# A change to a kernel

A Trainium2 kernel in Tile. Each change is traced through the code before it is run; then its result is given, and at the end why.

## The inputs

From the reference program:

~~~python
D_MODEL = 1024
BATCH = 1
SEQ = 512
DEPTH = 1
HG_HEADS = 8
HG_DK = 128
HG_DV = D_MODEL // HG_HEADS
HG_CHUNK = 64
RET_HEADS = 8
RET_DV = D_MODEL // RET_HEADS
RET_DK = RET_DV // 2
RET_CHUNK = 128
ROPE_BASE = 10000.0
EPS = 1e-6
HG_Q = HG_HEADS * HG_DK
HG_V = HG_HEADS * HG_DV
RET_Q = RET_HEADS * RET_DK
RET_V = RET_HEADS * RET_DV
SPLITS = [HG_Q, HG_Q, HG_V, HG_V, RET_Q, RET_Q, RET_V, RET_V, D_MODEL, D_MODEL]
D_IN = sum(SPLITS)
DEPTH_2 = 2
N_A_LAYERS = DEPTH_2 // 2
N_B_LAYERS = DEPTH_2 - N_A_LAYERS
CONV_WIDTH = 31
HEAD_DIM = 64
N_HEADS = D_MODEL // HEAD_DIM
N_KV_HEADS = N_HEADS // 4
GROUP = N_HEADS // N_KV_HEADS
WINDOW = 128
BLOCK = 128
N_BUCKETS = 32
MAX_DISTANCE = 128
D_FF = -(-8 * D_MODEL // (3 * 256)) * 256
NEG_INF = -1e30
_drawn_inputs = setup_inputs
def setup_inputs(seed=0):
    out = dict(first_inputs(seed))
    for name, value in second_inputs(seed + 1).items():
        if name != "x":
            out[name + "_2"] = value
    return out
def setup_inputs(seed=0):
    import zlib
    import numpy as np
    out = dict(_drawn_inputs(seed))
    spreads = {}
    factors = {'norm_g': 3.268,
     'b_ada': 3.12,
     'hg_lb_logits': 7.003,
     'hg_norm_g': 8.0,
     'ret_norm_g': 8.0,
     'conv_b_pw1_2': 3.627,
     'conv_ln_b_2': 3.868,
     'norm_kv_2': 4.274,
     'sinks_2': 8.0}
    for name, (base, spread) in spreads.items():
        noise = np.random.default_rng([zlib.crc32(name.encode()), seed]).standard_normal(out[name].shape)
        drawn = base * np.exp(spread * noise) if base else spread * noise
        out[name] = __import__('jax').numpy.asarray(drawn.astype(out[name].dtype))
    for name, factor in factors.items():
        out[name] = (out[name] * factor).astype(out[name].dtype)
    return out
~~~

## The kernel

This version passes the check below. Parts that the changes do not touch are left out, as marked.

~~~python
from contextlib import ExitStack
import numpy as np
import concourse.bass as bass
import concourse.tile as tile
from concourse import mybir
from concourse._compat import with_exitstack
F32 = mybir.dt.float32
F32R = mybir.dt.float32r
U8 = mybir.dt.uint8
AF = mybir.ActivationFunctionType
ALU = mybir.AluOpType
AX = mybir.AxisListType
PSUM = bass.MemoryType.PSUM
DRAM = bass.MemoryType.DRAM
P = 128
S = 512
D = 1024
NT = S // P
KD = D // P
EPS = 1e-6
NEG = -1e30
DFF = 2816
KF = DFF // P
TAPS = 31
AHEAD = 300
ON_VECTOR = (1, 2, 4)
ON_POOL = (0, 3)
SHARED = {4: 24}
HG_RATE = 0.5
RET_RATE = 0.6
BKT = 384
def _constants():
# ... lines 33 to 45 left out
    c["cs"] = np.stack([np.tile(np.cos(ang).astype(f32), (4, 1)),
                        np.tile(np.sin(ang).astype(f32), (4, 1))], 1)
# ... lines 48 to 66 left out
def block_kernel(ctx: ExitStack, tc, a, out):
    nc = tc.nc
    sb = ctx.enter_context(tc.tile_pool(name="sb", bufs=1))
    psp = ctx.enter_context(tc.tile_pool(name="psp", bufs=1, space=PSUM))
    drp = ctx.enter_context(tc.tile_pool(name="drp", bufs=1, space=DRAM))
    V, A, G, T = nc.vector, nc.scalar, nc.gpsimd, nc.tensor
    mult, add, sub = ALU.mult, ALU.add, ALU.subtract
    ctx.enter_context(tc.manual_schedule(engines={mybir.EngineType.PE}))
    def const(name, shape, dt=F32):
        return sb.tile(shape, dt, name=name, tag=name)
    def big(name, dt=F32, shape=None):
        return sb.tile(shape or [P, 4096], dt, name=name, tag="big", bufs=7)
    def scr(name, shape=(P, 512), dt=F32):
        return sb.tile(list(shape), dt, name=name, tag="scr", bufs=7)
    def mid(name, shape=(P, 1024), dt=F32):
        return sb.tile(list(shape), dt, name=name, tag="mid", bufs=6)
    def small(name, n, dt=F32):
        return sb.tile([P, n], dt, name=name, tag="small", bufs=24)
    def mm_ps(name="mm"):
        return psp.tile([P, 512], F32, name=name, tag="mm", bufs=4)
    def aux_ps(name="aux"):
        return psp.tile([P, 512], F32, name=name, tag="aux", bufs=4)
    w_in, w_out = a["w_in"][0], a["w_out"][0]
    w_pw1, w_pw2 = a["conv_w_pw1_2"][0], a["conv_w_pw2_2"][0]
    w_kv, w_q, w_o = a["w_kv_2"], a["w_q_2"][0], a["w_o_2"][0]
    plan = []
    def plan_fm(w, c0):
        plan.append((w, 0, KD, [(c0, P)], None))
    def plan_pair(w, cols, perm):
        for k0 in range(0, KD, 4):
            plan.append((w, k0, 4, cols, perm))
    def plan_tm(w, nk, c0, n=512, k_off=0):
        ch = 1024 // n
        for k0 in range(0, nk, ch):
            plan.append((w, k_off + k0, min(ch, nk - k0), [(c0, n)], None))
    def perm_rot():
        def src(z):
            return lambda t: t.rearrange("p k (h z i) -> p k h z i", h=4, z=2)[:, :, :, z, :]
        def dst(z):
            return lambda t: t.rearrange("p k (z h i) -> p k z h i", h=4, z=2)[:, :, z, :, :]
        return [(src(z), dst(z)) for z in range(2)]
    def perm_q():
        def src(z):
            return lambda t: t.rearrange("p k (z i e) -> p k z i e", z=2, i=2)[:, :, z, :, :]
        def dst(z):
            return lambda t: t.rearrange("p k (i z e) -> p k i z e", z=2, i=2)[:, :, :, z, :]
        return [(src(z), dst(z)) for z in range(2)]
    FF = (8, 7, 7)
    plan_tm(w_in, KD, 2 * D)
    plan_tm(w_in, KD, 2 * D + 512)
    for g in range(4):
        for c0 in (D, D + P, 0, P):
# ... lines 119 to 122 left out
    for c0 in (5 * D, 3 * D, 7 * D, 6 * D, 8 * D):
        for cg in range(2):
            plan_tm(w_in, KD, c0 + cg * 512)
    for cg in range(2):
        plan_tm(w_out, KD, cg * 512)
    for i in range(KD):
        plan_fm(w_pw1, i * P)
        plan_fm(w_pw1, D + i * P)
    for _ in range(2):
        for cg in range(2):
            plan_tm(w_pw2, KD, cg * 512)
    def plan_ffn(l):
        base = 0
        for half in FF:
            for m in range(base, base + half):
                plan_fm(a["ffn_w_up_2"][l], m * P)
                plan_fm(a["ffn_w_up_2"][l], DFF + m * P)
            for cg in range(2):
                plan_tm(a["ffn_w_down_2"][l], half, cg * 512, k_off=base)
            base += half
    plan_ffn(0)
    plan_fm(w_kv, 0)
    plan_fm(w_kv, P)
    plan_tm(w_kv, KD, 256, 256)
    for tt in range(2):
        for ip in range(2):
            plan_pair(w_q, [(tt * 512 + ip * 128, 128), (tt * 512 + ip * 128 + 256, 128)], perm_q())
    for tt in range(2):
        for cg in range(2):
            plan_tm(w_o, 4, cg * 512, k_off=4 * tt)
    plan_ffn(1)
    def load_w(w, k0, nk, cols):
        n = sum(c for _, c in cols)
        w32 = sb.tile([P, nk, n], F32, name="w32", tag="w32", bufs=3)
        wv = w[k0 * P:(k0 + nk) * P, :].rearrange("(k p) n -> p k n", p=P)
        o = 0
        for c0, c in cols:
            nc.sync.dma_start(out=w32[:, :, o:o + c], in_=wv[:, :, c0:c0 + c])
            o += c
        return w32
    def split_w(w32, perm):
        nk, n = w32.shape[1], w32.shape[2]
        hi = sb.tile([P, nk, n], F32R, name="whi", tag="whi", bufs=3)
        lo = sb.tile([P, nk, n], F32R, name="wlo", tag="wlo", bufs=3)
        with tc.high_priority(offset=AHEAD):
            for src, dst in perm or [(lambda t: t, lambda t: t)]:
                A.activation(out=dst(hi), in_=src(w32), func=AF.Copy)
                V.tensor_tensor(out=dst(lo), in0=src(w32), in1=dst(hi).bitcast(F32), op=sub)
        return hi, lo
# ... lines 172 to 174 left out
    def load_next():
        raw.append(load_w(*plan[len(raw)][:-1]))
    def split_next():
        if len(raw) == len(loaded):
            load_next()
        loaded.append(split_w(raw[len(loaded)], plan[len(loaded)][-1]))
    def take(w, k0, c0):
        i = taken[0]
        taken[0] += 1
        while len(loaded) < min(len(plan), i + 1 + ahead[0]):
            split_next()
        p = plan[i]
        assert p[1] == k0 and p[3][0][0] == c0 and p[0].tensor.name == w.tensor.name and p[0].offset == w.offset, (i, p, k0, c0)
        return loaded[i]
    def mm3(ps, lh, ll, rh, rl, start, stop):
        T.matmul(ps, lhsT=lh, rhs=rh, start=start, stop=False)
        T.matmul(ps, lhsT=lh, rhs=rl, start=False, stop=False)
        T.matmul(ps, lhsT=ll, rhs=rh, start=False, stop=stop)
    def fm_seq(w, tiles, xT, first=0, hook=None):
        xh, xl = xT
        ws, pss = [], []
        for c0, _ in tiles[:first]:
            ws.append(take(w, 0, c0))
            pss.append(mm_ps("fm"))
        for half in range(2):
            for i in range(first):
                hs = slice(half * 256, half * 256 + 256)
                for k in range(KD):
                    mm3(pss[i][:, hs], ws[i][0][:, k, :], ws[i][1][:, k, :], xh[:, k, hs], xl[:, k, hs],
                        k == 0, k == KD - 1)
                if half:
                    tiles[i][1](pss[i])
                if hook:
                    hook(half, i)
                yield
        for c0, evac in tiles[first:]:
            wh, wl = take(w, 0, c0)
            ps = mm_ps("fm")
            for k in range(KD):
                mm3(ps, wh[:, k, :], wl[:, k, :], xh[:, k, :], xl[:, k, :], k == 0, k == KD - 1)
                if k % 2 and k < KD - 1:
                    yield
            evac(ps)
            yield
    def fm_pair(w, c0, xT, evac):
        xh, xl = xT
        ps = [mm_ps(f"pair{m}") for m in range(2)]
# ... lines 222 to 233 left out
    def tm_seq(w, nk, c0, xT, evac, n=512, k_off=0, tail=1, hook=None, toks=range(NT)):
        xh, xl = xT
        ch = 1024 // n
        chunks = [(k0, min(ch, nk - k0)) for k0 in range(0, nk, ch)]
        ps = {t: mm_ps(f"tm{t}") for t in toks}
        def one(t, k0, k, wt):
            ts = slice(t * P, (t + 1) * P)
            mm3(ps[t][:, :n], xh[:, k0 + k, ts], xl[:, k0 + k, ts], wt[0][:, k, :], wt[1][:, k, :],
                k0 + k == 0, k0 + k == nk - 1)
        for k0, kk in chunks[:-tail]:
            wt = take(w, k_off + k0, c0)
            for k in range(kk):
                for t in toks:
                    one(t, k0, k, wt)
                    if t == 1:
                        yield
                yield
        wts = [take(w, k_off + k0, c0) for k0, _ in chunks[-tail:]]
        for t in toks:
            for (k0, kk), wt in zip(chunks[-tail:], wts):
                for k in range(kk):
                    one(t, k0, k, wt)
            evac(t, ps[t][:, :n])
            if hook:
                hook(t)
            yield
    side = []
    due = [0.0]
    def step():
        while side:
            try:
                next(side[0])
                return
            except StopIteration:
                side.pop(0)
    def go(gen, rate=0.0):
        for _ in gen:
            due[0] += rate
            while due[0] >= 1.0:
                due[0] -= 1.0
                step()
    def drain():
        while side:
            step()
    def rstd_of(ss, n, scale, name):
        r = small(name, n)
        V.tensor_scalar(out=r, in0=ss, scalar1=scale, scalar2=EPS, op0=mult, op1=add)
        G.tensor_tensor(out=r, in0=r, in1=mhalf[:, :n], op=ALU.pow)
        return r
    def sum_sq(x_t, name, parts=1):
        ss = small(name, parts)
        n = D // parts
        for i in range(parts):
            junk = scr("junk") if parts > 1 else mid("junk")
            A.activation(out=junk, in_=x_t[:, i * n:(i + 1) * n], func=AF.Square, accum_out=ss[:, i:i + 1])
        return ss
    def new_T(name):
        return big(name + "h", F32R, [P, KD, S]), big(name + "l", F32R, [P, KD, S])
    def transpose_t(src, t, dst):
        h, l = dst
        for q in range(2):
            ps = aux_ps("tr")
            for k in range(4):
                T.transpose(ps[:, k * P:(k + 1) * P], src[:, (4 * q + k) * P:(4 * q + k + 1) * P], ident)
            p3 = ps.rearrange("p (k q) -> p k q", k=4)
            hv, lv = h[:, 4 * q:4 * q + 4, t * P:(t + 1) * P], l[:, 4 * q:4 * q + 4, t * P:(t + 1) * P]
            A.activation(out=hv, in_=p3, func=AF.Copy)
            V.tensor_tensor(out=lv, in0=p3, in1=hv.bitcast(F32), op=sub)
    def transpose_k(src, k, evac):
        ps = aux_ps("tr")
        for t in range(NT):
            T.transpose(ps[:, t * P:(t + 1) * P], src[:, t, k * P:(k + 1) * P], ident)
        evac(k, ps)
    def split_plain(dst):
        h, l = dst
        def evac(k, ps):
            A.activation(out=h[:, k, :], in_=ps, func=AF.Copy)
            V.tensor_tensor(out=l[:, k, :], in0=ps, in1=h[:, k, :].bitcast(F32), op=sub)
        return evac
    def bcast_row(name, ap, n=D):
        t = sb.tile([P, n], F32, name=name, tag="row", bufs=3)
        nc.sync.dma_start(out=t, in_=bass.AP(tensor=ap.tensor, offset=ap.offset, ap=[[0, P], [1, n]]))
        return t
# ... lines 317 to 320 left out
    def ada_load(cols):
        w = big("wad", shape=[P, 8, 512])
        n = 512 // len(cols)
        for k0 in range(0, 8, 4):
            for i, c0 in enumerate(cols):
                nc.sync.dma_start(out=w[:, k0:k0 + 4, i * n:(i + 1) * n], in_=wa[:, k0:k0 + 4, c0:c0 + n])
        return w
    NF = KD // 2
# ... lines 329 to 341 left out
    mhalf = const("mhalf", [P, 32])
# ... lines 343 to 354 left out
        def finish():
            pv = aux_ps("pv")
            T.transpose(pv[:, :n], vrow[:n], ident[:n, :n])
            V.tensor_copy(vcol, pv[:, :n])
        return finish
    def col(name, i=0):
        return vecs[name][:, i:i + 1]
# ... lines 362 to 365 left out
    A.activation(out=sgc, in_=cT, func=AF.Sigmoid)
    V.tensor_tensor(out=cT, in0=cT, in1=sgc, op=mult)
# ... lines 368 to 381 left out
    V.tensor_scalar(out=bcol[:, 1, :], in0=bcol[:, 1, :], scalar1=1.0, scalar2=None, op0=add)
    hT = new_T("hT")
    vh = big("vh", shape=[P, NT, D])
    def evac_v(dst, cg):
        def ev(t, ps):
            A.activation(out=dst[:, t, cg * 512:(cg + 1) * 512], in_=ps, func=AF.Copy)
        return ev
    def ada_pe(w):
        pt = aux_ps("adat")
        for g in range(4):
            T.matmul(pt[g * 32:(g + 1) * 32, :], lhsT=cpad[:, g, :], rhs=w[:, 4 + g, :], start=True, stop=True)
        return pt
    def ada_dve(w, on_act=False):
        sv = scr("ada")
        if on_act:
            A.activation(out=sv, in_=w[:, 0, :], func=AF.Copy, scale=cT[:, 0:1])
        else:
            V.tensor_scalar(out=sv, in0=w[:, 0, :], scalar1=cT[:, 0:1], scalar2=None, op0=mult)
        for k in range(1, 4):
            V.scalar_tensor_tensor(out=sv, in0=w[:, k, :], scalar=cT[:, k:k + 1], in1=sv, op0=mult, op1=add)
        return sv
    def ada_join(pt, sv):
        V.tensor_tensor(out=sv, in0=pt, in1=sv, op=add)
        return sv
    trs, cps = {}, {}
    def h_transposes(fp):
        for k in (2 * fp, 2 * fp + 1):
            transpose_k(xn, k, lambda k, ps: trs.update({k: ps}))
    def columns(fp, part):
        ps = cps[fp] = aux_ps("adap")
        for j in range(4):
            T.matmul(ps[:, j:j + 1], lhsT=part[:, j * P:(j + 1) * P], rhs=ones[:, 0:1], start=True, stop=True)
    def scale_shift(fp):
        o = 2 * fp
        sv = scol[:, :, o:o + 2]
        V.tensor_tensor(out=sv, in0=cps[fp][:, :4].rearrange("p (s k) -> p s k", s=2), in1=bcol[:, :, o:o + 2], op=add)
        V.tensor_tensor(out=sv[:, 1, :], in0=sv[:, 1, :], in1=vecs["norm_g"][:, o:o + 2], op=mult)
    def h_first(k):
        ps = trs[k]
        t = trs[k] = scr("hs")
        A.activation(out=hT[0][:, k, :], in_=ps, func=AF.Identity, scale=scol[:, 1, k:k + 1], bias=scol[:, 0, k:k + 1])
        V.tensor_scalar(out=t, in0=ps, scalar1=scol[:, 1, k:k + 1], scalar2=scol[:, 0, k:k + 1], op0=mult, op1=add)
    def h_rest(k):
        V.tensor_tensor(out=hT[1][:, k, :], in0=trs[k], in1=hT[0][:, k, :].bitcast(F32), op=sub)
# ... lines 426 to 443 left out
        for _ in range(4):
# ... lines 445 to 455 left out
    V.tensor_tensor(out=lbm, in0=l0, in1=l1, op=ALU.max)
    V.tensor_tensor(out=lbe[:, 0:8], in0=l0, in1=lbm, op=sub)
    V.tensor_tensor(out=lbe[:, 8:16], in0=l1, in1=lbm, op=sub)
    A.activation(out=lbe, in_=lbe, func=AF.Exp)
    V.tensor_tensor(out=lbm, in0=lbe[:, 0:8], in1=lbe[:, 8:16], op=add)
    V.reciprocal(lbm, lbm)
    V.tensor_tensor(out=lb, in0=lbe[:, 0:8], in1=lbm, op=mult)
    V.tensor_scalar(out=omlb, in0=lb, scalar1=-1.0, scalar2=1.0, op0=mult, op1=add)
# ... lines 464 to 473 left out
    oA = big("oA", shape=[P, NT, D])
# ... lines 475 to 484 left out
        V.tensor_tensor(out=qt, in0=qt, in1=ft, op=mult)
# ... lines 486 to 549 left out
    for g in range(4):
        hg = big("hg", shape=[P, 4, 1024])
        def ev_f(j, g=g, hg=hg):
            def ev(ps):
                h = 2 * g + j
                js = slice(j * 512, (j + 1) * 512)
                sg = scr("sgf")
                A.activation(out=sg, in_=ps, func=AF.Sigmoid)
                V.tensor_scalar(out=hg[:, 0, js], in0=sg, scalar1=omlb[:, h:h + 1], scalar2=lb[:, h:h + 1],
                                op0=mult, op1=add)
                V.tensor_scalar(out=hg[:, 1, js], in0=hg[:, 0, js], scalar1=-1.0, scalar2=1.0, op0=mult, op1=add)
            return ev
        def ev_q(j, hg=hg):
            def ev(ps):
                sg = scr("sgq")
                A.activation(out=sg, in_=ps, func=AF.Sigmoid)
                V.tensor_tensor(out=hg[:, 2, j * 512:(j + 1) * 512], in0=ps, in1=sg, op=mult)
            return ev
# ... lines 568 to 572 left out
    qkt = big("qkt", shape=[P, 2, 2, 2, S])
    def rotate(dst):
        got = {}
        def ev(m, ps):
            x1, x2 = scr(f"rx{m}1"), scr(f"rx{m}2")
            V.tensor_tensor(out=x1, in0=ps, in1=cs[:, 0, :], op=mult)
            V.tensor_tensor(out=x2, in0=ps, in1=cs[:, 1, :], op=mult)
            got[m] = (x1, x2)
            if m == 0:
                return
            r1, r2 = scr("r1"), scr("r2")
            V.tensor_tensor(out=r1, in0=got[0][0], in1=got[1][1], op=sub)
            V.tensor_tensor(out=r2, in0=got[0][1], in1=got[1][0], op=add)
            for hh in range(4):
                for z, r in ((0, r1), (1, r2)):
                    p0 = (hh % 2) * 64 + z * 32
                    nc.sync.dma_start(out=dst[p0:p0 + 32, hh // 2, :], in_=r[hh * 32:(hh + 1) * 32, :])
        return ev
    for ni, base in ((0, 4 * D), (1, 4 * D + 512)):
# ... lines 592 to 594 left out
    for cg in range(2):
# ... lines 596 to 600 left out
        def table(hp):
            decs[hp] = mid("dec", (P, 2, 512))
            nc.gpsimd.dma_start(out=decs[hp], in_=a["decay"][:, 2 * hp:2 * hp + 2, :])
        def scores(h):
            dec = decs[h // 2][:, h % 2, :]
            qh = qkt[(h % 2) * 64:(h % 2) * 64 + 64, 0, h // 4, (h % 4) // 2, :]
            kh = qkt[(h % 2) * 64:(h % 2) * 64 + 64, 1, h // 4, (h % 4) // 2, :]
            st = [scr(f"st{i}") for i in range(3)]
            sts[h] = [st[0][:, 0:512], st[1][:, 0:384], st[2][:, 0:256], st[2][:, 256:384]]
            for j in range(4):
                n = 512 - j * P
                pa = aux_ps("rs")
                T.matmul(pa[:, :n], lhsT=kh[:, j * P:(j + 1) * P], rhs=qh[:, j * P:], start=True, stop=True)
                V.tensor_tensor(out=sts[h][j], in0=pa[:, :n], in1=dec[:, :n], op=mult)
        def outputs(h):
            po = aux_ps("ro")
            for t in range(4):
                for s in range(t + 1):
                    T.matmul(po[:, t * P:(t + 1) * P], lhsT=sts[h][s][:, (t - s) * P:(t - s + 1) * P],
                             rhs=rv[:, s, h * P:(h + 1) * P], start=(s == 0), stop=(s == t))
            A.activation(out=oB[:, :, h * P:(h + 1) * P], in_=po.rearrange("p (t e) -> p t e", t=4), func=AF.Copy)
# ... lines 622 to 634 left out
        ss = small(name + "ss", 32)
# ... lines 636 to 647 left out
    def ev_gate(o, cg, silu):
        def ev(t, ps):
            sg = scr("gs")
            A.activation(out=sg, in_=ps, func=AF.Sigmoid)
            if silu:
                V.tensor_tensor(out=sg, in0=ps, in1=sg, op=mult)
            ov = o[:, t, cg * 512:(cg + 1) * 512]
            V.tensor_tensor(out=ov, in0=ov, in1=sg, op=mult)
        return ev
    gb = bcast_row("gb", a["b_ada"][0, 2 * D:])
# ... lines 658 to 673 left out
    def small_weights():
# ... lines 675 to 680 left out
        for _ in range(16):
# ... lines 682 to 690 left out
        wds = drp.tile([4, KD, P, 8], F32, name="wds", tag="wds")
# ... lines 692 to 698 left out
        yield
    def both(*gens):
        gens = list(gens)
        while gens:
            for g in list(gens):
                if next(g, g) is g:
                    gens.remove(g)
            yield
    side.append(both(retention(), gate_mod(), small_weights()))
    for cg in range(2):
        go(tm_seq(w_in, KD, 3 * D + cg * 512, hT, ev_gate(oA, cg, True)), RET_RATE)
    for cg in range(2):
# ... lines 711 to 713 left out
    for cg in range(2):
# ... lines 715 to 718 left out
    mT = new_T("mT")
    def ev_m(cg):
        g = ev_gate(oB, cg, False)
        def ev(t, ps):
            g(t, ps)
            cs_ = slice(cg * 512, (cg + 1) * 512)
            V.tensor_tensor(out=oA[:, t, cs_], in0=oA[:, t, cs_], in1=oB[:, t, cs_], op=add)
        return ev
    def m_transposes(ks):
        for k in ks:
            transpose_k(oA, k, split_plain(mT))
            yield
    go(tm_seq(w_in, KD, 8 * D, hT, ev_m(0)))
    m0 = tm_seq(w_in, KD, 8 * D + 512, hT, ev_m(1))
    next(m0), next(m0)
    side.append(m_transposes(range(4)))
    go(m0, 0.3)
    drain()
    def residual(cg, scale=None):
        def ev(t, ps):
            xv = x[:, t, cg * 512:(cg + 1) * 512]
            if scale is None:
                V.tensor_tensor(out=xv, in0=ps, in1=xv, op=add)
            else:
                y = scr("y")
                V.tensor_tensor(out=y, in0=ps, in1=scale[:, cg * 512:(cg + 1) * 512], op=mult)
                V.tensor_tensor(out=xv, in0=xv, in1=y, op=add)
        return ev
    def norm_row(x_t, g_row, name, dst=None):
        ss = sum_sq(x_t, name + "s", 2)
        s1 = small(name + "t", 1)
        V.tensor_tensor(out=s1, in0=ss[:, 0:1], in1=ss[:, 1:2], op=add)
        r = rstd_of(s1, 1, 1.0 / D, name + "r")
        d = mid(name) if dst is None else dst
        V.scalar_tensor_tensor(out=d, in0=x_t, scalar=r[:, 0:1], in1=g_row, op0=mult, op1=mult)
        return d
    def last_projection(gens, dst, g_row, pre=None):
        xs = {}
        go(gens(0, residual(0), None))
        def ev(t, ps):
            residual(1)(t, ps)
        def hook(t):
            if pre:
                pre(t)
            xs[t] = norm_row(x[:, t, :], g_row, "nx")
            if t >= 2:
                transpose_t(xs[t - 2], t - 2, dst)
        go(gens(1, ev, hook))
        def rest(half, i):
            if half == 0 and i < 2:
                transpose_t(xs[2 + i], 2 + i, dst)
        return rest
    fgr = bcast_row("fgr", a["final_g"])
    cvT = new_T("cvT")
    side.append(m_transposes(range(4, 8)))
    wo0 = tm_seq(w_out, KD, 0, mT, residual(0, gb))
    for _ in range(5):
        next(wo0)
    drain()
    go(wo0)
    nmr = bcast_row("nmr", a["norm_mix_2"][0])
    xs = {}
    def wo_hook(t):
        xv = norm_row(x[:, t, :], fgr, "fg", dst=x[:, t, :])
        xs[t] = norm_row(xv, nmr, "nx")
        if t >= 3:
            transpose_t(xs[t - 3], t - 3, cvT)
    go(tm_seq(w_out, KD, 512, mT, residual(1, gb), tail=2, hook=wo_hook))
    transpose_t(xs[1], 1, cvT)
    def rest_cv(half, i):
        if half == 0 and i < 2:
            transpose_t(xs[2 + i], 2 + i, cvT)
    yc = big("yc", shape=[P, KD, S])
    apad = big("apad", shape=[P, 7, S + 32])
    for i in range(7):
# ... lines 794 to 796 left out
    def tap_w(i, j):
        return wdT[:, i, j % 4, j // 4:j // 4 + 1]
    def on_vector(i, ap_, n=TAPS):
        acc = aux_ps("acc")
        def tap(j):
            if j == 0:
                V.tensor_scalar(out=acc, in0=ap_[:, 0:S], scalar1=tap_w(i, 0), scalar2=col("b_dw", i), op0=mult, op1=add)
            else:
                V.scalar_tensor_tensor(out=yc[:, i, :] if j == TAPS - 1 else acc, in0=ap_[:, j:j + S],
                                       scalar=tap_w(i, j), in1=acc, op0=mult, op1=add)
        for j in range(n):
            taps.append(lambda j=j: tap(j))
        return lambda: V.tensor_tensor(out=yc[:, i, :], in0=yc[:, i, :], in1=acc, op=add)
    ptaps = []
    joins = []
    def on_pool(i, ap_, j0=0):
        def tap(j):
            if j == j0:
                A.activation(out=yc[:, i, :], in_=ap_[:, j:j + S], func=AF.Identity, scale=tap_w(i, j),
                             bias=0.0 if j0 else col("b_dw", i))
            else:
                pr = scr("pr")
                A.activation(out=pr, in_=ap_[:, j:j + S], func=AF.Copy, scale=tap_w(i, j))
                G.tensor_tensor(out=yc[:, i, :], in0=yc[:, i, :], in1=pr, op=add)
        for j in range(j0, TAPS):
            ptaps.append(lambda j=j: tap(j))
    def on_tensor(i, ap_):
        ad = drp.tile([P, S + 32], F32, name="ad", tag="ad", bufs=2)
# ... lines 825 to 830 left out
        G.tensor_tensor(out=wg, in0=m32.rearrange("p (o f) -> p o f", o=1).to_broadcast([P, 32, 32]),
                        in1=wcol[:, i, :].rearrange("p (n o) -> p n o", o=1).to_broadcast([P, 32, 32]), op=mult)
        def products(u0=0, n=S, between=None):
            py = aux_ps("py")
            for b in range(8):
                if between and b in (5, 6):
                    next(between)
                for g in range(4):
                    T.matmul(py[g * 32:(g + 1) * 32, :n], lhsT=wg[:, g * 8 + b, :],
                             rhs=rt[:, g, 4 * b + u0:4 * b + u0 + n], start=(b == 0), stop=(b == 7))
            A.activation(out=yc[:, i, u0:u0 + n], in_=py[:, :n], func=AF.Identity, bias=col("b_dw", i))
        return products
    tiles = []
    late = []
    for i in range(KD):
        box = {}
        def ev_a(ps, box=box):
            box["a"] = ps
        def ev_g(ps, i=i, box=box):
# ... lines 850 to 860 left out
            elif i in ON_POOL:
                on_pool(i, ap_)
            else:
                late.append(on_tensor(i, ap_))
        tiles += [(i * P, ev_a), (D + i * P, ev_g)]
    bp2 = bcast_row("bp2", a["conv_b_pw2_2"][0])
    for t in range(NT):
        for cg in range(2):
            xv = x[:, t, cg * 512:(cg + 1) * 512]
            G.tensor_tensor(out=xv, in0=xv, in1=bp2[:, cg * 512:(cg + 1) * 512], op=add)
    def conv_main():
        n = 0
        for _ in fm_seq(w_pw1, tiles, cvT, first=2, hook=rest_cv):
            n += 1
            for _ in range(2 if n % 4 else 1):
                if taps:
                    taps.pop(0)()
            for _ in range(1):
                if ptaps:
                    ptaps.pop(0)()
            yield
    go(conv_main())
    while taps or ptaps:
        if ptaps:
            ptaps.pop(0)()
# ... lines 886 to 889 left out
    HALF = S // 2
    stat_ps = []
    sqs = {}
    def centred(i, hs=slice(0, S)):
        if i not in sqs:
            sqs[i] = scr("lsq")
        V.tensor_tensor(out=yc[:, i, hs], in0=yc[:, i, hs], in1=shift[:, hs], op=sub)
        A.activation(out=sqs[i][:, hs], in_=yc[:, i, hs], func=AF.Square)
    def sums(tiles_, half, first):
        if first:
            stat_ps.append([mm_ps(f"st{half}{q}") for q in range(2)])
        hs = slice(half * HALF, (half + 1) * HALF)
        for q in range(2):
            for g, i in enumerate(tiles_):
                T.matmul(stat_ps[half][q][g * 32:(g + 1) * 32, :HALF], lhsT=ones[:, :32],
                         rhs=(sqs[i] if q else yc[:, i, :])[:, hs], start=first, stop=not first)
    sT = new_T("sT")
# ... lines 907 to 909 left out
        A.activation(out=sc_[:, :HALF], in_=stat_ps[half][0][:, :HALF], func=AF.Copy)
# ... lines 911 to 925 left out
        V.tensor_tensor(out=vr[:, 0:2], in0=vr[:, 0:2], in1=vr[:, 0:2], op=mult)
        V.scalar_tensor_tensor(out=vr[:, 0:2], in0=vr[:, 2:4], scalar=EPS, in1=vr[:, 0:2], op0=add, op1=sub)
        G.tensor_tensor(out=vr[:, 0:2], in0=vr[:, 0:2], in1=mhalf[:, :2], op=ALU.pow)
# ... lines 929 to 955 left out
    V.tensor_scalar(out=shift, in0=pm, scalar1=1.0 / 256, scalar2=None, op0=mult)
    g0, g1 = (0, 1, 2, 5), (3, 4, 6, 7)
# ... lines 958 to 961 left out
    for half in range(2):
# ... lines 963 to 965 left out
    lns = [layer_norm(half) for half in range(2)]
# ... lines 967 to 974 left out
    def ffn(l, fT, first_hook, last):
        wu, wdn = a["ffn_w_up_2"][l], a["ffn_w_down_2"][l]
        base = 0
        for hf, half in enumerate(FF):
            hh = big("hidh", F32R, [P, 8, S])
            hl = big("hidl", F32R, [P, 8, S])
            tl = []
            for i in range(half):
                box = {}
                def ev_g(ps, box=box):
                    sg = scr("fs")
                    A.activation(out=sg, in_=ps, func=AF.Sigmoid)
                    V.tensor_tensor(out=sg, in0=ps, in1=sg, op=mult)
                    box["s"] = sg
                def ev_u(ps, i=i, box=box, hh=hh, hl=hl):
                    hd = scr("hd")
                    V.tensor_tensor(out=hd, in0=ps, in1=box["s"], op=mult)
                    A.activation(out=hh[:, i, :], in_=hd, func=AF.Copy)
                    V.tensor_tensor(out=hl[:, i, :], in0=hd, in1=hh[:, i, :].bitcast(F32), op=sub)
                tl += [((base + i) * P, ev_g), (DFF + (base + i) * P, ev_u)]
            go(fm_seq(wu, tl, fT, first=3 if hf == 0 else 0, hook=first_hook if hf == 0 else None))
            def gens(cg, ev, hook, base=base, half=half, hh=hh, hl=hl, hf=hf):
                return tm_seq(wdn, half, cg * 512, (hh, hl), ev, k_off=base, hook=hook,
                              tail=2 if hf == 2 and cg else 1)
            if hf < 2:
                for cg in range(2):
                    go(gens(cg, residual(cg), None))
            else:
                last(gens)
            base += half
    fT0 = new_T("fT0")
    nf0 = bcast_row("nf0", a["norm_ffn_2"][0])
    xs0 = {}
    def pw2_hook(t):
        xs0[t] = norm_row(x[:, t, :], nf0, "nx")
        if t == 3:
            transpose_t(xs0[2], 2, fT0)
    for half in range(2):
        for cg in range(2):
            for n, _ in enumerate(tm_seq(w_pw2, KD, cg * 512, sT, residual(cg), hook=pw2_hook if cg else None,
                                         tail=2 if half and cg else 1, toks=range(2 * half, 2 * half + 2))):
                if not half and not cg:
                    if n == 2:
                        sums(g1, 1, False)
                        next(lns[1])
                    elif n in (4, 8, 9, 10):
                        next(lns[1], None)
                if half and cg and n in (0, 3):
                    transpose_t(xs0[n // 3], n // 3, fT0)
    def rest0(half, i):
        if half == 0 and i == 0:
            transpose_t(xs0[3], 3, fT0)
    brow = drp.tile([16, P, BKT], F32, name="brow", tag="brow")
    snk = const("snk", [P, 16])
    sap = a["sinks_2"]
    def bias_rows():
        oh = scr("oh", (32, BKT))
        nc.gpsimd.dma_start(out=oh, in_=a["onehot"])
        ng = scr("ng", (16, BKT))
        nc.gpsimd.dma_start(out=ng, in_=a["negrow"])
        rb = const("rb", [32, 16])
        nc.gpsimd.dma_start(out=rb, in_=a["rel_bias_2"])
        nc.gpsimd.dma_start(out=snk, in_=bass.AP(tensor=sap.tensor, offset=sap.offset, ap=[[0, P], [1, 16]]))
        pb = aux_ps("pb")
        T.matmul(pb[:16, :BKT], lhsT=rb, rhs=oh, start=True, stop=True)
        V.tensor_tensor(out=ng, in0=pb[:16, :BKT], in1=ng, op=add)
        nc.gpsimd.dma_start(out=brow, in_=ng.rearrange("h (o v) -> h o v", o=1).to_broadcast([16, P, BKT]))
    an = [None] * NT
    def last_ffn0(gens):
        bias_rows()
        go(gens(0, residual(0), None))
        def hook(t):
            ss = sum_sq(x[:, t, :], "ans", 2)
            s1 = small("ant", 1)
            V.tensor_tensor(out=s1, in0=ss[:, 0:1], in1=ss[:, 1:2], op=add)
            rs[t] = rstd_of(s1, 1, 1.0 / D, "anr")
            an[t] = mid("an")
            V.scalar_tensor_tensor(out=an[t], in0=x[:, t, :], scalar=rs[t][:, 0:1], in1=gkv, op0=mult, op1=mult)
            if t >= 2:
                transpose_t(an[t - 2], t - 2, kvT)
        go(gens(1, residual(1), hook))
    rs = {}
    kvT = new_T("kvT")
    gkv = bcast_row("gkv", a["norm_kv_2"])
    ffn(0, fT0, rest0, last_ffn0)
    aT = new_T("aT")
    gaq = bcast_row("gaq", a["norm_mix_2"][1])
    def rest_kv(half, i):
        if half == 0 and i < 2:
            transpose_t(an[2 + i], 2 + i, kvT)
    def q_norm(t):
        d = mid("aq")
        V.scalar_tensor_tensor(out=d, in0=x[:, t, :], scalar=rs[t][:, 0:1], in1=gaq, op0=mult, op1=mult)
        return d
    def q_transposes():
        d = q_norm(0)
        for t in range(NT):
            yield
            dn = q_norm(t + 1) if t + 1 < NT else None
            yield
            transpose_t(d, t, aT)
            d = dn
    kT = mid("kT", (P, 2, S))
    vv = mid("vv", (P, NT, 256))
    def ev_k(m):
        return lambda ps: A.activation(out=kT[:, m, :], in_=ps, func=AF.Copy)
    def ev_vv(t, ps):
        A.activation(out=vv[:, t, :], in_=ps, func=AF.Copy)
    go(fm_seq(w_kv, [(0, ev_k(0)), (P, ev_k(1))], kvT, first=2, hook=rest_kv))
    side.append(q_transposes())
    go(tm_seq(w_kv, KD, 256, kvT, ev_vv, n=256), 0.7)
# ... lines 1086 to 1089 left out
    qTb = big("qTb", shape=[P, 4, 2, S])
    def q_proj(tt):
        for ip in range(2):
            def ev(m, ps, ip=ip):
                A.activation(out=qTb[:, tt * 2 + ip, m, :], in_=ps, func=AF.Copy)
            yield from fm_pair(w_q, tt * 512 + ip * 128, aT, ev)
# ... lines 1096 to 1099 left out
        tt, z = kv // 2, kv % 2
        rows = slice(z * 64, z * 64 + 64)
        k0 = 0 if n else P
        nk = 256 - k0
# ... lines 1104 to 1115 left out
        V.tensor_reduce(out=m4, in_=sc[:, :, k0:], axis=AX.X, op=ALU.max)
        V.tensor_tensor(out=m4, in0=m4, in1=sk, op=ALU.max)
        V.tensor_tensor(out=es, in0=sk, in1=m4, op=sub)
        V.tensor_scalar(out=m4, in0=m4, scalar1=-1.0, scalar2=None, op0=mult)
        A.activation(out=es, in_=es, func=AF.Exp)
# ... lines 1121 to 1123 left out
        V.tensor_tensor(out=sm, in0=sm, in1=es, op=add)
# ... lines 1125 to 1157 left out
        A.activation(out=oh, in_=p3, func=AF.Copy)
        V.tensor_tensor(out=ol, in0=p3, in1=oh.bitcast(F32), op=sub)
    def attention():
        att_a(0)
        yield
        att_a(1)
        yield
        for i in range(len(groups)):
            att_b(i)
            if i + 2 < len(groups):
                att_a(i + 2)
            yield
            att_c(i)
            yield
    oT = new_T("oT")
    go(q_proj(0))
    side.append(attention())
    step(), step()
    go(q_proj(1), 12 / 16)
    def wo_part(tt, cg, ev, hook=None, tail=1):
        return tm_seq(w_o, 4, cg * 512, (oT[0][:, 4 * tt:], oT[1][:, 4 * tt:]), ev, k_off=4 * tt, hook=hook, tail=tail)
    for _ in range(7):
        step()
    for cg in range(2):
        go(wo_part(0, cg, residual(cg)), 0.75)
    drain()
    fT1 = new_T("fT1")
    rest1 = last_projection(lambda cg, ev, hook: wo_part(1, cg, ev, hook, tail=2 if cg else 1), fT1,
                            bcast_row("nf1", a["norm_ffn_2"][1]))
    nfr = bcast_row("nfr", a["norm_final_2"])
    def last_ffn1(gens):
        go(gens(0, residual(0), None))
        def hook(t):
            o = norm_row(x[:, t, :], nfr, "ot")
            nc.sync.dma_start(out=out[0, t * P:(t + 1) * P, :], in_=o)
        go(gens(1, residual(1), hook))
    ffn(1, fT1, rest1, last_ffn1)
    assert taken[0] == len(plan)
_INS = ["x", "c", "norm_g", "w_ada", "b_ada", "w_in", "hg_lb_logits", "hg_norm_g", "ret_norm_g", "w_out", "final_g",
        "norm_mix_2", "norm_ffn_2", "conv_w_pw1_2", "conv_b_pw1_2", "conv_w_dw_2", "conv_b_dw_2", "conv_ln_g_2",
        "conv_ln_b_2", "conv_w_pw2_2", "conv_b_pw2_2", "norm_kv_2", "w_kv_2", "w_q_2", "w_o_2", "sinks_2",
        "rel_bias_2", "ffn_w_up_2", "ffn_w_down_2", "norm_final_2"]
def kernel(**inputs):
    import concourse.bacc as _bacc
    from concourse.bass_utils import run_bass_kernel_spmd as _run
    nc = _bacc.Bacc("TRN2", target_bir_lowering=False, num_devices=1)
    arrays, args = {}, {}
    data = {n: inputs[n] for n in _INS}
    data.update(_constants())
    for name, v in data.items():
        v = np.ascontiguousarray(v)
        arrays[f"in_{name}_dram"] = v
        args[name] = nc.dram_tensor(f"in_{name}_dram", v.shape, mybir.dt.from_np(v.dtype), kind="ExternalInput").ap()
    out = nc.dram_tensor("out_0_dram", (1, S, D), F32, kind="ExternalOutput").ap()
# ... lines 1212 to 1216 left out
~~~

## The check

Each version is built for the chip and then run in the instruction-level simulator with its race detector on. The run must end, and the outputs must be finite and agree with the reference within bounds. A version can fail by a data race, a semaphore race, a deadlock, NaN or inf, wrong values, a read of memory that it has not written, or a refusal by the build. The simulator fills memory that was never written with NaN and refuses most reads of bytes that still belong to an earlier tile. Tile gives a tile its slot at its first write; tiles of one tag take their slots in the order in which the code first writes them, while other ready work may be reordered; a deadlock over slots is found when the kernel is built. The race detector takes semaphore waits and drains, with what follows from them, as order. Queue order serves between TensorE's matmuls and transposes, except in the row-tile case below; on another engine it does not order a compute instruction's write after an earlier compute instruction's read, whatever the distance. It also counts as data races, when nothing orders them, two engines on one PSUM bank and 32-partition quadrant, reads included; two matmuls from different row tiles of one tiling mode into one bank and quadrant; and two Pool instructions in which different Q7 cores both read or both write the same 16 partitions, the cores being counted from each operand's start partition. A wait on an engine's compute instruction covers its earlier compute instructions. Most reads of SBUF or PSUM bytes last written under another tensor's name are refused, padding included.

## Change 1, to the kernel above

~~~diff
--- before.py
+++ after.py
@@ -99,6 +99,10 @@
         ch = 1024 // n
         for k0 in range(0, nk, ch):
             plan.append((w, k_off + k0, min(ch, nk - k0), [(c0, n)], None))
+    def plan_halves(w, nk, k_off=0):
+        for _ in range(2):
+            for cg in range(2):
+                plan_tm(w, nk, cg * 512, k_off=k_off)
     def perm_rot():
         def src(z):
             return lambda t: t.rearrange("p k (h z i) -> p k h z i", h=4, z=2)[:, :, :, z, :]
@@ -123,22 +127,22 @@
     for c0 in (5 * D, 3 * D, 7 * D, 6 * D, 8 * D):
         for cg in range(2):
             plan_tm(w_in, KD, c0 + cg * 512)
-    for cg in range(2):
-        plan_tm(w_out, KD, cg * 512)
+    plan_halves(w_out, KD)
     for i in range(KD):
         plan_fm(w_pw1, i * P)
         plan_fm(w_pw1, D + i * P)
-    for _ in range(2):
-        for cg in range(2):
-            plan_tm(w_pw2, KD, cg * 512)
+    plan_halves(w_pw2, KD)
     def plan_ffn(l):
         base = 0
         for half in FF:
             for m in range(base, base + half):
                 plan_fm(a["ffn_w_up_2"][l], m * P)
                 plan_fm(a["ffn_w_up_2"][l], DFF + m * P)
-            for cg in range(2):
-                plan_tm(a["ffn_w_down_2"][l], half, cg * 512, k_off=base)
+            if l == 0 and base + half == KF:
+                plan_halves(a["ffn_w_down_2"][l], half, base)
+            else:
+                for cg in range(2):
+                    plan_tm(a["ffn_w_down_2"][l], half, cg * 512, k_off=base)
             base += half
     plan_ffn(0)
     plan_fm(w_kv, 0)
@@ -147,9 +151,9 @@
     for tt in range(2):
         for ip in range(2):
             plan_pair(w_q, [(tt * 512 + ip * 128, 128), (tt * 512 + ip * 128 + 256, 128)], perm_q())
-    for tt in range(2):
-        for cg in range(2):
-            plan_tm(w_o, 4, cg * 512, k_off=4 * tt)
+    for cg in range(2):
+        plan_tm(w_o, 4, cg * 512)
+    plan_halves(w_o, 4, 4)
     plan_ffn(1)
     def load_w(w, k0, nk, cols):
         n = sum(c for _, c in cols)
@@ -245,7 +249,7 @@
             for k in range(kk):
                 for t in toks:
                     one(t, k0, k, wt)
-                    if t == 1:
+                    if t == 1 and len(toks) == NT:
                         yield
                 yield
         wts = [take(w, k_off + k0, c0) for k0, _ in chunks[-tail:]]
@@ -289,9 +293,9 @@
         return ss
     def new_T(name):
         return big(name + "h", F32R, [P, KD, S]), big(name + "l", F32R, [P, KD, S])
-    def transpose_t(src, t, dst):
+    def transpose_t(src, t, dst, qs=(0, 1)):
         h, l = dst
-        for q in range(2):
+        for q in qs:
             ps = aux_ps("tr")
             for k in range(4):
                 T.transpose(ps[:, k * P:(k + 1) * P], src[:, (4 * q + k) * P:(4 * q + k + 1) * P], ident)
@@ -732,9 +736,13 @@
     m0 = tm_seq(w_in, KD, 8 * D + 512, hT, ev_m(1))
     next(m0), next(m0)
     side.append(m_transposes(range(4)))
-    go(m0, 0.3)
+    for n, _ in enumerate(m0):
+        if n >= 2 and side:
+            step()
+        if n >= 14:
+            transpose_t(oA[:, n - 14, :], n - 14, mT, (1,))
     drain()
-    def residual(cg, scale=None):
+    def residual(cg, scale=None, ss=None):
         def ev(t, ps):
             xv = x[:, t, cg * 512:(cg + 1) * 512]
             if scale is None:
@@ -743,51 +751,59 @@
                 y = scr("y")
                 V.tensor_tensor(out=y, in0=ps, in1=scale[:, cg * 512:(cg + 1) * 512], op=mult)
                 V.tensor_tensor(out=xv, in0=xv, in1=y, op=add)
+            if ss is not None:
+                if t not in ss:
+                    ss[t] = small("ss", 2)
+                A.activation(out=scr("junk"), in_=xv, func=AF.Square, accum_out=ss[t][:, cg:cg + 1])
         return ev
-    def norm_row(x_t, g_row, name, dst=None):
-        ss = sum_sq(x_t, name + "s", 2)
+    def rstd_x(ss, t, name):
         s1 = small(name + "t", 1)
-        V.tensor_tensor(out=s1, in0=ss[:, 0:1], in1=ss[:, 1:2], op=add)
-        r = rstd_of(s1, 1, 1.0 / D, name + "r")
-        d = mid(name) if dst is None else dst
-        V.scalar_tensor_tensor(out=d, in0=x_t, scalar=r[:, 0:1], in1=g_row, op0=mult, op1=mult)
+        V.tensor_tensor(out=s1, in0=ss[t][:, 0:1], in1=ss[t][:, 1:2], op=add)
+        return rstd_of(s1, 1, 1.0 / D, name + "r")
+    def norm_row(ss, t, g_row, name):
+        r = rstd_x(ss, t, name)
+        d = mid(name)
+        V.scalar_tensor_tensor(out=d, in0=x[:, t, :], scalar=r[:, 0:1], in1=g_row, op0=mult, op1=mult)
         return d
-    def last_projection(gens, dst, g_row, pre=None):
-        xs = {}
-        go(gens(0, residual(0), None))
-        def ev(t, ps):
-            residual(1)(t, ps)
+    def in_halves(gens, dst, norm, scale=None, between=None):
+        ss, xs = {}, {}
         def hook(t):
-            if pre:
-                pre(t)
-            xs[t] = norm_row(x[:, t, :], g_row, "nx")
-            if t >= 2:
-                transpose_t(xs[t - 2], t - 2, dst)
-        go(gens(1, ev, hook))
-        def rest(half, i):
-            if half == 0 and i < 2:
-                transpose_t(xs[2 + i], 2 + i, dst)
+            xs[t] = norm(ss, t)
+        for half in range(2):
+            for cg in range(2):
+                last = half and cg
+                for n, _ in enumerate(gens(cg, residual(cg, scale, ss), hook=hook if cg else None, tail=2 if last else 1,
+                                           toks=range(2 * half, 2 * half + 2))):
+                    if between:
+                        between(half, cg, n)
+                    if last and n < 2:
+                        transpose_t(xs[n], n, dst)
+        def rest(half, i, of=3):
+            if half == 0 and i in (0, of - 1):
+                transpose_t(xs[2 if i == 0 else 3], 2 if i == 0 else 3, dst)
         return rest
     fgr = bcast_row("fgr", a["final_g"])
     cvT = new_T("cvT")
-    side.append(m_transposes(range(4, 8)))
-    wo0 = tm_seq(w_out, KD, 0, mT, residual(0, gb))
-    for _ in range(5):
-        next(wo0)
-    drain()
-    go(wo0)
     nmr = bcast_row("nmr", a["norm_mix_2"][0])
-    xs = {}
-    def wo_hook(t):
-        xv = norm_row(x[:, t, :], fgr, "fg", dst=x[:, t, :])
-        xs[t] = norm_row(xv, nmr, "nx")
-        if t >= 3:
-            transpose_t(xs[t - 3], t - 3, cvT)
-    go(tm_seq(w_out, KD, 512, mT, residual(1, gb), tail=2, hook=wo_hook))
-    transpose_t(xs[1], 1, cvT)
-    def rest_cv(half, i):
-        if half == 0 and i < 2:
-            transpose_t(xs[2 + i], 2 + i, cvT)
+    def two_norms(ss, t):
+        y = mid("xg")
+        V.tensor_tensor(out=y, in0=x[:, t, :], in1=fgr, op=mult)
+        st = small("st", 2)
+        A.activation(out=mid("junk"), in_=y, func=AF.Square, accum_out=st[:, 1:2])
+        V.tensor_tensor(out=st[:, 0:1], in0=ss[t][:, 0:1], in1=ss[t][:, 1:2], op=add)
+        V.tensor_scalar(out=st[:, 0:1], in0=st[:, 0:1], scalar1=1.0 / D, scalar2=EPS, op0=mult, op1=add)
+        e = small("ste", 1)
+        V.tensor_scalar(out=e, in0=st[:, 0:1], scalar1=EPS, scalar2=None, op0=mult)
+        V.scalar_tensor_tensor(out=st[:, 1:2], in0=st[:, 1:2], scalar=1.0 / D, in1=e, op0=mult, op1=add)
+        G.tensor_tensor(out=st, in0=st, in1=mhalf[:, :2], op=ALU.pow)
+        d = mid("nx")
+        V.scalar_tensor_tensor(out=d, in0=y, scalar=st[:, 1:2], in1=nmr, op0=mult, op1=mult)
+        A.activation(out=x[:, t, :], in_=y, func=AF.Copy, scale=st[:, 0:1])
+        return d
+    def last_m(half, cg, n):
+        if half == 0 and cg == 0 and n < 2:
+            transpose_t(oA[:, 2 + n, :], 2 + n, mT, (1,))
+    rest_cv = in_halves(lambda cg, ev, **kw: tm_seq(w_out, KD, cg * 512, mT, ev, **kw), cvT, two_norms, gb, last_m)
     yc = big("yc", shape=[P, KD, S])
     apad = big("apad", shape=[P, 7, S + 32])
     for i in range(7):
@@ -870,7 +886,7 @@
             G.tensor_tensor(out=xv, in0=xv, in1=bp2[:, cg * 512:(cg + 1) * 512], op=add)
     def conv_main():
         n = 0
-        for _ in fm_seq(w_pw1, tiles, cvT, first=2, hook=rest_cv):
+        for _ in fm_seq(w_pw1, tiles, cvT, first=3, hook=rest_cv):
             n += 1
             for _ in range(2 if n % 4 else 1):
                 if taps:
@@ -993,37 +1009,25 @@
                     V.tensor_tensor(out=hl[:, i, :], in0=hd, in1=hh[:, i, :].bitcast(F32), op=sub)
                 tl += [((base + i) * P, ev_g), (DFF + (base + i) * P, ev_u)]
             go(fm_seq(wu, tl, fT, first=3 if hf == 0 else 0, hook=first_hook if hf == 0 else None))
-            def gens(cg, ev, hook, base=base, half=half, hh=hh, hl=hl, hf=hf):
-                return tm_seq(wdn, half, cg * 512, (hh, hl), ev, k_off=base, hook=hook,
-                              tail=2 if hf == 2 and cg else 1)
+            def gens(cg, ev, base=base, half=half, hh=hh, hl=hl, **kw):
+                return tm_seq(wdn, half, cg * 512, (hh, hl), ev, k_off=base, **kw)
             if hf < 2:
                 for cg in range(2):
-                    go(gens(cg, residual(cg), None))
+                    go(gens(cg, residual(cg)))
             else:
                 last(gens)
             base += half
     fT0 = new_T("fT0")
     nf0 = bcast_row("nf0", a["norm_ffn_2"][0])
-    xs0 = {}
-    def pw2_hook(t):
-        xs0[t] = norm_row(x[:, t, :], nf0, "nx")
-        if t == 3:
-            transpose_t(xs0[2], 2, fT0)
-    for half in range(2):
-        for cg in range(2):
-            for n, _ in enumerate(tm_seq(w_pw2, KD, cg * 512, sT, residual(cg), hook=pw2_hook if cg else None,
-                                         tail=2 if half and cg else 1, toks=range(2 * half, 2 * half + 2))):
-                if not half and not cg:
-                    if n == 2:
-                        sums(g1, 1, False)
-                        next(lns[1])
-                    elif n in (4, 8, 9, 10):
-                        next(lns[1], None)
-                if half and cg and n in (0, 3):
-                    transpose_t(xs0[n // 3], n // 3, fT0)
-    def rest0(half, i):
-        if half == 0 and i == 0:
-            transpose_t(xs0[3], 3, fT0)
+    def ln_steps(half, cg, n):
+        if half or cg:
+            return
+        if n == 1:
+            sums(g1, 1, False)
+        for _ in range((0, 1, 1, 0, 2)[n] if n < 5 else 0):
+            next(lns[1], None)
+    rest0 = in_halves(lambda cg, ev, **kw: tm_seq(w_pw2, KD, cg * 512, sT, ev, **kw), fT0,
+                      lambda ss, t: norm_row(ss, t, nf0, "nx"), between=ln_steps)
     brow = drp.tile([16, P, BKT], F32, name="brow", tag="brow")
     snk = const("snk", [P, 16])
     sap = a["sinks_2"]
@@ -1039,29 +1043,23 @@
         T.matmul(pb[:16, :BKT], lhsT=rb, rhs=oh, start=True, stop=True)
         V.tensor_tensor(out=ng, in0=pb[:16, :BKT], in1=ng, op=add)
         nc.gpsimd.dma_start(out=brow, in_=ng.rearrange("h (o v) -> h o v", o=1).to_broadcast([16, P, BKT]))
-    an = [None] * NT
+    rs = {}
+    def norm_kv(ss, t):
+        rs[t] = rstd_x(ss, t, "an")
+        d = mid("an")
+        V.scalar_tensor_tensor(out=d, in0=x[:, t, :], scalar=rs[t][:, 0:1], in1=gkv, op0=mult, op1=mult)
+        return d
     def last_ffn0(gens):
         bias_rows()
-        go(gens(0, residual(0), None))
-        def hook(t):
-            ss = sum_sq(x[:, t, :], "ans", 2)
-            s1 = small("ant", 1)
-            V.tensor_tensor(out=s1, in0=ss[:, 0:1], in1=ss[:, 1:2], op=add)
-            rs[t] = rstd_of(s1, 1, 1.0 / D, "anr")
-            an[t] = mid("an")
-            V.scalar_tensor_tensor(out=an[t], in0=x[:, t, :], scalar=rs[t][:, 0:1], in1=gkv, op0=mult, op1=mult)
-            if t >= 2:
-                transpose_t(an[t - 2], t - 2, kvT)
-        go(gens(1, residual(1), hook))
-    rs = {}
+        rests.append(in_halves(gens, kvT, norm_kv))
+    rests = []
     kvT = new_T("kvT")
     gkv = bcast_row("gkv", a["norm_kv_2"])
     ffn(0, fT0, rest0, last_ffn0)
     aT = new_T("aT")
     gaq = bcast_row("gaq", a["norm_mix_2"][1])
     def rest_kv(half, i):
-        if half == 0 and i < 2:
-            transpose_t(an[2 + i], 2 + i, kvT)
+        rests[0](half, i, 2)
     def q_norm(t):
         d = mid("aq")
         V.scalar_tensor_tensor(out=d, in0=x[:, t, :], scalar=rs[t][:, 0:1], in1=gaq, op0=mult, op1=mult)
@@ -1174,23 +1172,28 @@
     side.append(attention())
     step(), step()
     go(q_proj(1), 12 / 16)
-    def wo_part(tt, cg, ev, hook=None, tail=1):
-        return tm_seq(w_o, 4, cg * 512, (oT[0][:, 4 * tt:], oT[1][:, 4 * tt:]), ev, k_off=4 * tt, hook=hook, tail=tail)
+    def wo_part(tt, cg, ev, **kw):
+        return tm_seq(w_o, 4, cg * 512, (oT[0][:, 4 * tt:], oT[1][:, 4 * tt:]), ev, k_off=4 * tt, **kw)
     for _ in range(7):
         step()
     for cg in range(2):
         go(wo_part(0, cg, residual(cg)), 0.75)
     drain()
     fT1 = new_T("fT1")
-    rest1 = last_projection(lambda cg, ev, hook: wo_part(1, cg, ev, hook, tail=2 if cg else 1), fT1,
-                            bcast_row("nf1", a["norm_ffn_2"][1]))
+    nf1 = bcast_row("nf1", a["norm_ffn_2"][1])
+    rest1 = in_halves(lambda cg, ev, **kw: wo_part(1, cg, ev, **kw), fT1, lambda ss, t: norm_row(ss, t, nf1, "nx"))
     nfr = bcast_row("nfr", a["norm_final_2"])
     def last_ffn1(gens):
-        go(gens(0, residual(0), None))
+        ss = {}
+        go(gens(0, residual(0, None, ss)))
         def hook(t):
-            o = norm_row(x[:, t, :], nfr, "ot")
-            nc.sync.dma_start(out=out[0, t * P:(t + 1) * P, :], in_=o)
-        go(gens(1, residual(1), hook))
+            r = rstd_x(ss, t, "ot")
+            o = mid("ot")
+            for cg in range(2):
+                cs_ = slice(cg * 512, (cg + 1) * 512)
+                V.scalar_tensor_tensor(out=o[:, cs_], in0=x[:, t, cs_], scalar=r[:, 0:1], in1=nfr[:, cs_], op0=mult, op1=mult)
+                (nc.scalar if cg else nc.sync).dma_start(out=out[0, t * P:(t + 1) * P, cs_], in_=o[:, cs_])
+        go(gens(1, residual(1, None, ss), hook=hook, tail=2))
     ffn(1, fT1, rest1, last_ffn1)
     assert taken[0] == len(plan)
 _INS = ["x", "c", "norm_g", "w_ada", "b_ada", "w_in", "hg_lb_logits", "hg_norm_g", "ret_norm_g", "w_out", "final_g",
~~~

### Trace

1. Inventory, in diff order.
 - `plan_halves` is new. The plans for `w_out`, `w_pw2`, the last down-projection part of `ffn` 0, and `w_o` rows 512 on go through it.
 - `tm_seq`: the yield at `t == 1` now needs four tokens.
 - `transpose_t` gains `qs`; each q uses one `aux` bank and four k-tiles of `dst`.
 - The `m0` loop replaces `go(m0, 0.3)` and emits transposes of `oA` into `mT` (tag `big`).
 - `residual` gains `ss`: a `small` tile, a `scr` junk, an ACT square.
 - `rstd_x`, `norm_row`, `in_halves` replace `last_projection`, `wo_hook` and `pw2_hook`; `m_transposes(range(4, 8))` is removed.
 - `two_norms`, `last_m`: `mid` and `small` tiles, in-place `x`.
 - `conv_main` uses `first=3`.
 - `gens`, `ln_steps`, `norm_kv`, `rest_kv`, `wo_part`, `last_ffn1` are rewritten; the output DMA is split over two queues.

2. Does the plan order match the order of `take`? `plan_halves(w, nk, k_off)` repeats cg 0, cg 1 twice. `in_halves` runs half 0 (cg 0, 1), then half 1 (cg 0, 1). For `ffn` 0 the last part has base 8+7 = 15 and half 7, and 15+7 = 22 = `KF`, so the condition holds exactly there. For `w_o`, `plan_tm(w_o, 4, cg * 512)` for both cg is matched by `wo_part(0, cg)`, and `plan_halves(w_o, 4, 4)` by rows k_off 4. `ffn` 1 keeps one pass per cg. The assert in `take` is met.

3. Yields of `tm_seq`. With n = 512, `ch` is 2 and nk = 8 gives chunks (0,2), (2,2), (4,2), (6,2). With tail 1, three chunks lie before the tail, making six k. For four tokens each k yields twice, 12 in all, and the tail yields once per token, 4: total 16. For two tokens there are 6 + 2 = 8.

4. The `m0` loop by hand. `next(m0), next(m0)` consumes two of the 16 yields, leaving 14. `for n, _ in enumerate(m0)` starts at 0, so the first trip is n = 0 (k = 1, `t == 1`). At n = 2 the first `step()` is taken. The trip n = 9 is the end of k = 5; n = 10, 11, 12, 13 follow the evacuations of tokens 0, 1, 2, 3. Then the generator ends. Can `if n >= 14` be true on any trip? The largest n is 13, so `transpose_t(oA[:, n - 14, :], n - 14, mT, (1,))` is never emitted here.

5. Who else writes `mT` k-tiles 4 to 7? `side.append(m_transposes(range(4)))` writes k 0 to 3 over all 512 columns: `transpose_k` handles four tokens per k, and `split_plain` writes `h[:, k, :]` and `l[:, k, :]`. The old `m_transposes(range(4, 8))` is removed by the diff. `last_m` emits `transpose_t(oA[:, 2 + n, :], 2 + n, mT, (1,))` for n = 0 and 1, hence tokens 2 and 3 with q = 1, which means k 4 to 7, columns 256 to 511. Tokens 0 and 1, columns 0 to 255 of k 4 to 7, have no writer in either half of the pair. The code up to the reader is printed from there on, so no hidden writer stands between.

6. Who reads those bytes first? `rest_cv = in_halves(... tm_seq(w_out, KD, cg * 512, mT, ev, **kw), ...)` begins with half 0, cg 0, toks 0 and 1. `one(t, k0, k, wt)` takes `xh[:, k0 + k, ts]` as the stationary operand. For k0 = 0 and 2 it reads k-tiles 0 to 3, which are written. At k0 = 4, k = 0, t = 0 it reads `mT[0][:, 4, 0:128]`, which nothing wrote under that name. `mT` is a `big` tile among seven slots; whether its slot held an earlier tile or nothing, the bytes are either foreign or never written. Either form is refused on every schedule, because no instruction that writes them exists.

7. Could something stop the kernel before that read? The `m0` trips only call `step()` on the four `m_transposes`, whose source columns 0 to 511 of `oA` come from the completed `ev_m(0)`; `drain()` follows. Four `mm` banks are held by `m0`, and `aux` banks by the transposes, so the two tags do not compete. No cycle appears there.

8. Other places, briefly. In `two_norms`, y = x·g; st0 becomes mean(x²) + EPS, and st1 becomes mean(y²) + EPS·(mean(x²) + EPS), which to the power −0.5 is the product of both factors. The algebra is right, and x is rewritten only after its readers in Tile's own dependencies. `mid` use: xg, junk, nx for tokens 0 and 1 take six slots; the transposes of tokens 0 and 1 at n = 0 and 1 of the last pass precede the hooks of tokens 2 and 3 in code order, so the slots come free.

9. `rest` under `first=3`: i = 0 gives token 2, i = 2 gives token 3. In half 0 only columns 0 to 255 are multiplied, and both are emitted before half 1. With `of=2` the indices are 0 and 1. For `first=3` the fourth `mm` bank serves tile 3, whose evacuation pairs with tile 2. This closes.

10. `ln_steps`: the tuple gives 0, 1, 1, 0, 2, four advances of `lns[1]`, against five calls before, the last four of which tolerated an ended generator. How many yields `layer_norm` has is left out, so whether four suffice stays undecided and carries no weight.

11. `last_ffn1`: each half of `o` is written by VectorE and leaves by its own queue, both HWDGE; Tile orders the DMA after the write. Sum columns 0 and 1 of `ss[t]` are written by cg 0 and cg 1 before `rstd_x` reads them. Nothing is unset.

12. Weighing. Step 10 is only a possibility, and comes later. Steps 4 to 6 are certain: the trip counter restarts at 0 after two yields were spent, the threshold 14 is out of reach, and the upper k-tiles of `mT` for tokens 0 and 1 stay unwritten. The forecast is a refused read in the first `w_out` pass, at the matmul for k = 4, token 0.

Verdict before the run: it reads memory that it has not written, or goes out of bounds (chance of passing: 3 in 100).

### Result

The version read memory that it had not written, or went out of bounds.

~~~text
RuntimeError: Attempt to read data for sbuf tensor mTh_3561 (id: 420) accessed memory that's potentially conflicting with
  - rv_2006 (line 78, id: 237)
~~~

## Trying a fix

Steps 4 to 6 found it. mTh_3561 (id 420) is the high part of `mT`; the first `w_out` pass reads unwritten bytes where rv_2006 (id 237, allocated at line 78, in `big`) lay. The repair must make trips 12 and 13 transpose tokens 0 and 1.

~~~diff
--- before.py
+++ after.py
@@ -740,6 +740,6 @@
         if n >= 2 and side:
             step()
-        if n >= 14:
-            transpose_t(oA[:, n - 14, :], n - 14, mT, (1,))
+        if n >= 12:
+            transpose_t(oA[:, n - 12, :], n - 12, mT, (1,))
     drain()
     def residual(cg, scale=None, ss=None):
~~~

Trips 10 to 13 follow the evacuations of tokens 0 to 3, so at 12 and 13 the upper columns of `oA` for tokens 0 and 1 are final. With `last_m` all of k-tiles 4 to 7 is written before its reader. The two added transposes use four passing `aux` banks. The open risk is `ln_steps`: four advances of `lns[1]` against five before, which could leave part of `sT` unwritten. Chance of passing: 80 in 100.

The patched version read memory that it had not written, or went out of bounds.

~~~text
RuntimeError: Attempt to read data for sbuf tensor sTh_5293 (id: 677) accessed memory that's potentially conflicting with
  - cvTh_3887 (line 78, id: 455)
~~~

### A second try, on top of the first

The first fault is gone: `mT` is read whole, and a second fault that it hid now shows. The message names sTh_5293 (id 677), the high part of `sT`, in bytes that were last those of cvTh_3887 (id 455, line 78, in `big`). Before the change the first `w_pw2` pass advanced `lns[1]` five times: at n = 2, 4, 8, 9 and 10, with two yields per k. That is once each at k = 1 and 2, twice at 4, once at 5. With one yield per k, `(0, 1, 1, 0, 2)` and `n < 5` keep four; the one at n = 5 is dropped. The left-out body likely writes the last of half 1 there, which the passes over tokens 2 and 3 read. The repair must restore that advance; n = 5 is its old place.

~~~diff
--- before.py
+++ after.py
@@ -1025,5 +1025,5 @@
         if n == 1:
             sums(g1, 1, False)
-        for _ in range((0, 1, 1, 0, 2)[n] if n < 5 else 0):
+        for _ in range((0, 1, 1, 0, 2, 1)[n] if n < 6 else 0):
             next(lns[1], None)
     rest0 = in_halves(lambda cg, ev, **kw: tm_seq(w_pw2, KD, cg * 512, sT, ev, **kw), fT0,
~~~

The pass has eight yields, n = 0 to 7, so n = 5 is reached, and `lns[1]` gets its five advances after the same k as before, all ahead of half 1. The default `None` tolerates an ended generator. No tile is added beyond those of the passing version. What remains is a third fault further on; `fT0`, `kvT` and `fT1` each get all four tokens by count, so that risk looks small. Chance of passing: 88 in 100.

The patched version passed the check.

The run confirms both hunks together, in the simulator and not on a chip. The patch cures both faults and gives up nothing. The second hunk, never run without the first, rests partly on a guess at the left-out `layer_norm`. "four passing `aux` banks" is false: with `(1,)` each transpose takes one, so two. "must make trips 12 and 13" is too strong: token 0 could go at 11. "No tile is added" leaves out change 1's `xg` and `ste`.

## Why change 1 failed

The deciding rule, that most reads of bytes last written under another tensor's name are refused, is stated in the check. Before the change `m_transposes(range(4, 8))` and a `drain()` after five `next(wo0)` calls, ahead of the matmuls for k = 4, protected these reads. By the code a chip would be harmed too, multiplying leftover bytes as `mT` (not run).

The second fault falls under the same rule: when a generator is advanced from another's yields, fewer yields must not drop an advance that a later reader needs.

The trace in hindsight. The forecast was right for the first result, and steps 4 to 6 decided it. Step 6 left open whether the slot was foreign or never written; the message settles it as foreign. Step 10's count of four advances against five was right and carried more weight than it was given: once `mT` was whole, the run stopped on `sT`, and the patched version with five advances passed. What the fifth advance writes is in left-out lines. Step 8's algebra takes `mhalf` as −0.5, whose fill is not printed.

To carry over. When a generator's work is moved into a trip-counted loop that starts after some `next` calls, count the remaining trips against each threshold. Then check that the new calls together write every k-tile and token range that the removed generator wrote, each ahead of its first read. Where a change alters how often a loop yields, count the advances that hang on its trips as well.
